# A change to a kernel

A Trainium2 kernel in raw Bass. Each change is traced through the code before it is run; then its result is given, and at the end why.

## The inputs

From the reference program:

~~~python
D_MODEL = 1024
BATCH = 1
SEQ = 256
DEPTH = 1
HEAD_DIM = 64
DIL_GROUPS = ((128, 1), (512, 4), (2048, 16))
DIL_HEADS = 4
DIL_WIDTH = len(DIL_GROUPS) * DIL_HEADS * HEAD_DIM
DIL_OUT = DIL_HEADS * HEAD_DIM
SWA_Q_HEADS = 16
SWA_KV_HEADS = 2
SWA_REP = SWA_Q_HEADS // SWA_KV_HEADS
SWA_WINDOW = 128
SWA_Q_WIDTH = SWA_Q_HEADS * HEAD_DIM
SWA_KV_WIDTH = SWA_KV_HEADS * HEAD_DIM
N_ALIBI_HEADS = SWA_Q_HEADS + len(DIL_GROUPS) * DIL_HEADS
ATTN_BLOCK = 128
SPLIT_SIZES = (DIL_WIDTH, DIL_WIDTH, DIL_WIDTH, SWA_Q_WIDTH, SWA_KV_WIDTH, SWA_KV_WIDTH, D_MODEL, D_MODEL)
SPLIT_POINTS = tuple(sum(SPLIT_SIZES[:i + 1]) for i in range(len(SPLIT_SIZES) - 1))
IN_COLS = sum(SPLIT_SIZES)
N_EXPERTS = 32
TOP_K = 4
D_FF = 1024
SWIGLU_LIMIT = 7.0
SWIGLU_ALPHA = 1.702
MOE_BLOCK = 128
LN_EPS = 1e-5
DEEPNORM_ALPHA = (2 * DEPTH) ** 0.25
DEEPNORM_BETA = (8 * DEPTH) ** -0.25
NEG_INF = -1e30
DEPTH_2 = 2
GRID_W = 64
CTX_LEN = 256
N_MIXERS = 2
CHUNK = 128
A_HEADS = 8
def setup_inputs(seed=0):
    out = dict(first_inputs(seed))
    for name, value in second_inputs(seed + 1).items():
        if name != "x":
            out[name + "_2"] = value
    return out
def setup_inputs(seed=0):
    import zlib
    import numpy as np
    out = dict(_drawn_inputs(seed))
    spreads = {}
    factors = {'sinks': 4.695,
     'b_gate': 6.561,
     'b_up': 8.0,
     'b_down': 4.538,
     'ctx_2': 4.363,
     'c_ctx_2': 5.753,
     'b_mod_2': 4.662,
     'a_norm_g_2': 27.799,
     'a_norm_b_2': 30.034,
     'a_b_s_2': 35.668,
     'b_w_gate_2': 4.322,
     'b_gate_bias_2': 8.0,
     'b_gn_g_2': 64.0}
    for name, (base, spread) in spreads.items():
        noise = np.random.default_rng([zlib.crc32(name.encode()), seed]).standard_normal(out[name].shape)
        drawn = base * np.exp(spread * noise) if base else spread * noise
        out[name] = __import__('jax').numpy.asarray(drawn.astype(out[name].dtype))
    for name, factor in factors.items():
        out[name] = (out[name] * factor).astype(out[name].dtype)
    return out
~~~

## The kernel

This version passes the check below. Parts that the changes do not touch are left out, as marked.

~~~python
from contextlib import ExitStack
import numpy as np
import concourse.bass as bass
from concourse import mybir
F32 = mybir.dt.float32
U32 = mybir.dt.uint32
I32 = mybir.dt.int32
ALU = mybir.AluOpType
ACT = mybir.ActivationFunctionType
AX = mybir.AxisListType
P = 128
D = 1024
KT = D // P
T = 256
TT = T // P
HD = 64
EPS = 1e-5
DIL_HEADS, DIL_GROUPS, SWA_PAIRS = 4, 3, 8
N_SLOPES = 28
SLOPES = [float(np.float32(2.0 ** (-8.0 * (h + 1) / N_SLOPES))) for h in range(N_SLOPES)]
Q_A, K_A, Q_B, K_B, V_T, GATE = 0, 6, 12, 20, 21, 28
V_COLS = 896
N_IN = 11
ALPHA1 = 2.0 ** 0.25
FAR = -1e34
NE, TOPK, SLOTS = 32, 4, 64
PASSES = T // SLOTS
# ... lines 28 to 33 stand in the diff
LOWEST = -3.0e38
SLOT = KT * 512
NSLOT = 6
class Marks:
    def __init__(self, nc, ctx):
        self.nc, self.ctx, self.sems, self.n, self.spare = nc, ctx, {}, {}, []
    def __call__(self, name):
        if name not in self.sems:
            self.sems[name] = self.spare.pop() if self.spare else self.ctx.enter_context(self.nc.semaphore(name))
# ... lines 43 to 47 left out
            def _(sp):
                for name in names:
                    sp.sem_clear(self.sems[name])
# ... lines 51 to 53 left out
    def up(self, ins, name, by=1):
# ... lines 55 to 60 left out
    def __call__(self, ins, name=None):
# ... lines 62 to 64 left out
class Banks:
    def __init__(self, marks):
        self.marks, self.used = marks, [0] * 8
    def plan(self, names, banks):
        table = {}
        for i, name in enumerate(names):
            bank = banks[i % len(banks)]
            table[name] = (bank, self.used[bank])
            self.used[bank] += 1
        return table
    def wait_free(self, pe, where):
        bank, nth = where
        if nth:
            pe.wait_ge(self.marks(f"bank_free{bank}"), nth)
    def fill(self, ins, where):
        ins.then_inc(self.marks(f"bank_full{where[0]}"), 1)
    def wait_full(self, eng, where):
        eng.wait_ge(self.marks(f"bank_full{where[0]}"), where[1] + 1)
    def free(self, ins, where):
        ins.then_inc(self.marks(f"bank_free{where[0]}"), 1)
    def free_chained(self, eng, ins, where):
        ins.then_inc(self.marks(f"bank_free{where[0]}"), 1)
        eng.wait_ge(self.marks(f"bank_free{where[0]}"), where[1] + 1)
class Ring:
    def __init__(self, marks, mem, chunks):
        self.marks, self.mem, self.chunks, self.sent = marks, mem, chunks, 0
        self.at = {}
        for n, (name, _, _) in enumerate(chunks):
            self.at.setdefault(name, n)
    def load(self, sp, end):
        for n in range(self.sent, min(end, len(self.chunks))):
            slot, nth = n % NSLOT, n // NSLOT
            _, src, size = self.chunks[n]
            if nth:
                sp.wait_ge(self.marks(f"chunk_used{slot}"), nth)
            sp.dma_start(self.mem[:, slot, 0:size], src).then_inc(self.marks(f"chunk_in{slot}"), 16)
        self.sent = max(self.sent, min(end, len(self.chunks)))
    def upto(self, name, count):
        return self.at[name] + count + NSLOT
    def wait(self, pe, name, i=0):
        n = self.at[name] + i
        pe.wait_ge(self.marks(f"chunk_in{n % NSLOT}"), 16 * (n // NSLOT + 1))
        return self.mem[:, n % NSLOT, :].rearrange("p (k j) -> p k j", k=KT)
    def used(self, ins, name, i=0):
        ins.then_inc(self.marks(f"chunk_used{(self.at[name] + i) % NSLOT}"), 1)
def products(nc, out, pairs):
    for i, (lhs, rhs) in enumerate(pairs):
        last = nc.tensor.matmul(out, lhs, rhs, start=i == 0, stop=i == len(pairs) - 1)
    return last
class Memory:
    def __init__(self, nc, ctx):
        def sb(name, shape, dtype=F32):
            return ctx.enter_context(nc.sbuf_tensor("sb_" + name, shape, dtype))
        self.ring = sb("ring", [P, NSLOT, SLOT])
        self.arena = sb("arena", [P, 16384])
        self.H = sb("H", [P, 4, D])
        self.X = sb("X", [P, 4, D])
# ... lines 122 to 131 left out
        self.ps = ctx.enter_context(nc.psum_tensor("ps", [P, 8, 512], F32))
    def const(self, name):
        a, n = CONST_AT[name]
        return self.consts[:, a:a + n]
    def part(self, start, *dims):
        size = int(np.prod(dims))
        flat = self.arena[:, start:start + size]
        names = "abcd"[:len(dims)]
        if len(dims) == 1:
            return flat
        return flat.rearrange(f"p ({' '.join(names)}) -> p {' '.join(names)}",
                              **{n: d for n, d in zip(names, dims)})
# ... lines 144 to 165 left out
    for block, (at, nk) in enumerate(((0, 128), (128, 256))):
# ... lines 167 to 172 left out
def attention(nc, d, m, M, banks, ring):
# ... lines 174 to 179 left out
    rows = m.H[:, :, :].rearrange("p a b -> p (a b)")
    xT = rows[:, 0:2048].rearrange("p (k t) -> p k t", k=KT)
    sc = rows[:, 2048:2048 + 2 * 772].rearrange("p (u c) -> p u c", u=2)
    spare = m.X[:, 2:4, :].rearrange("p a b -> p (a b)")
    dist = spare[:, 0:1536].rearrange("p (k c) -> p k c", k=4)
    sinks = spare[:, 1536:1552]
    X = m.X
    ident = m.const("ident")
    units = [("dil", h, b) for b in range(TT) for h in range(DIL_HEADS)]
    units += [("swa", t, b) for b in range(TT) for t in range(SWA_PAIRS)]
    def blocks(unit):
        return (DIL_GROUPS if unit[0] == "dil" else 2), unit[2] + 1
# ... lines 192 to 201 stand in the diff
            ring.load(sp, 2)
# ... lines 203 to 208 stand in the diff
        def _(pe):
            pe.wait_ge(M("xT_in"), 16)
            def channel_tile(chunk, j, out):
                return products(nc, out, [(w[:, k, j * P:(j + 1) * P], xT[:, k, :]) for k in range(KT)])
            w = ring.wait(pe, "w_in", 0)
            for n in range(10):
                if n and n % 2 == 0:
                    w = ring.wait(pe, "w_in", n // 2)
# ... lines 217 to 221 left out
                if n % 2:
                    pe.wait_ge(M(f"bank_full{where[0]}"), where[1] + 1)
                    pe.sem_inc(M(f"chunk_used{(ring.at['w_in'] + n // 2) % NSLOT}"), 1)
            w = ring.wait(pe, "w_in", 5)
# ... lines 226 to 228 left out
            for i in range(4):
                t, piece = i % 2, i // 2
                if i == 2:
                    w = ring.wait(pe, "w_in", 6)
# ... lines 233 to 238 left out
                if t:
                    pe.wait_ge(M(f"bank_full{where[0]}"), where[1] + 1)
                    pe.sem_inc(M(f"chunk_used{(ring.at['w_in'] + 5 + piece) % NSLOT}"), 1)
            for n in range(8):
                if n % 2 == 0:
                    w = ring.wait(pe, "w_in", 7 + n // 2)
# ... lines 245 to 249 left out
                if n % 2:
                    pe.wait_ge(M(f"bank_full{where[0]}"), where[1] + 1)
                    pe.sem_inc(M(f"chunk_used{(ring.at['w_in'] + 7 + n // 2) % NSLOT}"), 1)
            def scores(u):
# ... lines 254 to 258 left out
                for g in range(blocks(units[u])[0]):
                    if kind == "dil":
                        rows_ = slice((h % 2) * HD, (h % 2) * HD + HD)
                        qt, kt = Q_A + 2 * g + h // 2, K_A + 2 * g + h // 2
                    else:
                        rows_ = slice(g * HD, (g + 1) * HD)
                        qt, kt = Q_B + h, K_B
                    at = g * nk if kind == "dil" else g * 512
# ... lines 267 to 275 stand in the diff
                n_seg, nb = blocks(unit)
                turned = m.ps[:, 4:6, :].rearrange("p a b -> p (a b)")
                pe.wait_ge(M("probs_ready"), u + 1)
                if u:
                    pe.wait_ge(M("probsT_ready"), u)
                stride = nb * P + (1 if unit[0] == "swa" else 0)
                for g in range(n_seg):
                    for kb in range(nb):
                        at = g * stride + kb * P
                        i = g * nb + kb
                        last = nc.tensor.transpose(turned[:, i * P:(i + 1) * P], sc[:, u % 2, at:at + P], ident)
# ... lines 287 to 292 stand in the diff
                kind, h, b = unit
                for g in range(n_seg):
                    for kb in range(nb):
                        i = g * nb + kb
                        if kind == "dil":
                            rows_ = slice((h % 2) * HD, (h % 2) * HD + HD)
                            col, start, stop = g * 256 + h * HD, i == 0, i == n_seg * nb - 1
                        else:
                            rows_ = slice(g * HD, (g + 1) * HD)
                            col, start, stop = 768 + g * HD, kb == 0, kb == nb - 1
# ... lines 303 to 305 left out
            wa = ring.wait(pe, "w_proj_a", 0)
            wa = ring.mem[:, ring.at["w_proj_a"] % NSLOT, 0:2048].rearrange("p (k j) -> p k j", k=2)
            pe.wait_ge(M("o_ready"), len(units))
            for i in range(KT):
                if i % 4 == 0:
                    wb = ring.wait(pe, "w_proj_b", i // 4)
# ... lines 312 to 318 left out
                if j == 3:
                    pe.wait_ge(M(f"bank_full{where[0]}"), where[1] + 1)
                    pe.sem_inc(M(f"chunk_used{(ring.at['w_proj_b'] + i // 4) % NSLOT}"), 1)
                    if i == KT - 1:
                        pe.sem_inc(M(f"chunk_used{ring.at['w_proj_a'] % NSLOT}"), 1)
            pe.wait_ge(M("merged_ready"), KT)
            for i in range(4):
                half, t = i // 2, i % 2
                w = ring.wait(pe, "w_out", half)
                where = gx["x", i]
                banks.wait_free(pe, where)
                last = products(nc, m.ps[:, where[0], :], [(gates[:, k, t * P:(t + 1) * P], w[:, k, :]) for k in range(KT)])
                banks.fill(last, where)
                if t:
                    pe.wait_ge(M(f"bank_full{where[0]}"), where[1] + 1)
# ... lines 334 to 339 stand in the diff
                is_q = n < 3 or n >= 6
                ins = nc.scalar.activation(qk[:, 2 * n:2 * n + 2, :].rearrange("p a b -> p (a b)"), m.ps[:, where[0], :],
                                           ACT.Copy, scale=HD ** -0.5 if is_q else 1.0)
                banks.free_chained(act, ins, where)
                act.sem_inc(M("qkv_ready"), 1)
            where = gp["kb", 0]
            banks.wait_full(act, where)
            banks.free_chained(act, nc.scalar.activation(qk[:, K_B, :], m.ps[:, where[0], 0:T], ACT.Copy), where)
            act.sem_inc(M("qkv_ready"), 1)
            for i in range(4):
# ... lines 350 to 354 left out
                act.sem_inc(M("qkv_ready"), 1)
            for n in range(8):
# ... lines 357 to 360 left out
                act.sem_inc(M("gates_ready"), 1)
            def exps(u):
# ... lines 363 to 366 left out
                for s in range(n):
                    part = sc[:, u % 2, s * width:(s + 1) * width]
                    ins = nc.scalar.activation(part, part, ACT.Exp, bias=m.stats[:, 4 + 2 * (u % 2) + s:5 + 2 * (u % 2) + s],
                                               accum_out=m.stats[:, 8 + 2 * (u % 2) + s:9 + 2 * (u % 2) + s])
                ins.then_inc(M("exp_done"), 1)
            def turn(u):
                n_seg, nb = blocks(units[u])
                act.wait_ge(M("probsT_done"), u + 1)
                if u >= 2:
                    banks.wait_full(act, go["o", u - 2])
                n = n_seg * nb * P
# ... lines 378 to 388 stand in the diff
            dve.wait_ge(M("dist_in"), 32)
            def biased(u):
                kind, h, b = units[u]
                nk = P * (b + 1)
# ... lines 393 to 398 left out
                for g in range(n_seg):
                    if kind == "dil":
                        kindd, slope, col, src = 1 + g, SLOPES[16 + 4 * g + h], g * nk, g * nk
                    else:
                        kindd, slope, col, src = 0, SLOPES[8 * g + h], g * (nk + 1), g * 512
                        nc.vector.tensor_copy(sc[:, u % 2, col + nk:col + nk + 1], sinks[:, 8 * g + h:8 * g + h + 1]).then_inc(M("sink_set"), 1)
# ... lines 405 to 426 left out
            def out_of(u):
# ... lines 428 to 430 left out
                if kind == "dil":
                    rows_, tile = slice((h % 2) * HD, (h % 2) * HD + HD), h // 2
                else:
                    rows_, tile = slice(0, P), 2 + h
                ins = nc.vector.tensor_copy(oT[rows_, tile, b * P:(b + 1) * P], m.ps[rows_, where[0], 0:P])
                banks.free_chained(dve, ins, where)
                dve.sem_inc(M("o_ready"), 1)
# ... lines 438 to 447 left out
            for i in range(KT):
                where = gm["m", i]
                banks.wait_full(dve, where)
                ins = nc.vector.tensor_tensor(tmp, m.ps[:, where[0], :].rearrange("p (a b) -> p a b", a=2), both[:, :, i, :], ALU.mult)
# ... lines 452 to 455 left out
            for i in range(4):
# ... lines 457 to 460 left out
                ins = nc.vector.scalar_tensor_tensor(out=part, in0=part, scalar=ALPHA1, in1=m.ps[:, where[0], :], op0=ALU.mult, op1=ALU.add)
# ... lines 462 to 466 left out
def norm_dve(nc, dve, step, m, M, x, n, out=None):
# ... lines 468 to 483 left out
def load_rows(sp, M, m, sources):
    for i, src in enumerate(sources):
        sp.dma_start(row(m, i), src.to_broadcast([P, D])).then_inc(M("rows_in"), 16)
# ... lines 487 to 517 left out
def route(nc, d, m, M, banks, ring):
# ... lines 519 to 521 left out
    turn = banks.plan([("t", i) for i in range(4)], [4, 5, 6, 7])
    small = banks.plan([("logit", t) for t in range(TT)] + [("place", t) for t in range(TT)] + ["total", "gT"], [0, 1, 2, 3])
    with nc.Block() as block:
        @block.sync
        def _(sp):
            load_rows(sp, M, m, [d["lns"][i:i + 1, :] for i in range(4)])
            for dst, src in ((x.router, d["router_w"]), (x.router_b[0:1, :], d["router_b"]), (x.b_gate[0:NE, :], d["b_gate"]),
# ... lines 529 to 534 stand in the diff
            for i in range(4):
                t, half = i // 2, i % 2
                where = turn["t", i]
                banks.wait_free(pe, where)
                pe.wait_ge(M("y_ready"), t + 1)
                for k in range(4):
                    c = (4 * half + k) * P
                    last = nc.tensor.transpose(m.ps[:, where[0], k * P:(k + 1) * P], m.X[:, t, c:c + P], ident)
# ... lines 543 to 545 left out
            for t in range(TT):
                where = small["logit", t]
                banks.wait_free(pe, where)
                pairs = [(x.yT[:, k, t * P:(t + 1) * P], x.router[:, k, :]) for k in range(KT)]
# ... lines 550 to 552 left out
            for t in range(TT):
                where = small["place", t]
                banks.wait_free(pe, where)
                pairs = [(m.const("ones"), x.chosen[:, s, :]) for s in range(t)] + [(m.const("upto"), x.chosen[:, t, :])]
# ... lines 557 to 566 left out
        def _(act):
            for t in range(TT):
                norm_act(nc, act, m, M, n0 + t + 1)
            for i in range(4):
                t, half = i // 2, i % 2
                where = turn["t", i]
                banks.wait_full(act, where)
                ins = nc.scalar.activation(x.yT[:, 4 * half:4 * half + 4, t * P:(t + 1) * P],
                                           m.ps[:, where[0], :].rearrange("p (k c) -> p k c", k=4), ACT.Copy)
                banks.free_chained(act, ins, where)
                act.sem_inc(M("yT_ready"), 1)
            for t in range(TT):
                act.wait_ge(M("top_ready"), t + 1)
                nc.scalar.activation(x.exp[:, 0:TOPK], x.exp[:, 0:TOPK], ACT.Exp).then_inc(M("top_exp"), 1)
        @block.vector
        def _(dve):
            step = Chain(M, dve, "dve_step")
            dve.wait_ge(M("rows_in"), m.rows_sent)
            for t in range(TT):
                X = m.X[:, t, :]
# ... lines 587 to 590 left out
            for t in range(TT):
# ... lines 592 to 613 left out
                dve.sem_inc(M("gates_known"), 1)
            step(nc.vector.memset(x.place, -1.0))
            for t in range(TT):
                where = small["place", t]
                banks.wait_full(dve, where)
                ins = nc.vector.tensor_tensor(x.place[:, t, 0:NE], m.ps[:, where[0], 0:NE], x.chosen[:, t, :], ALU.mult)
# ... lines 620 to 629 left out
def moe(nc, d, m, M, banks, ring):
# ... lines 631 to 642 left out
    def at(p, e, base=0):
# ... lines 644 to 655 left out
    with nc.Block() as block:
        @block.sync
        def _(sp):
            with sp.Fori(1, NE) as e:
                for c in range(PER_EXPERT):
                    sp.wait_ge(M(used_base[c]), e + nth[c])
                    sp.dma_start(m.ring[:, slot[c], :], d["moe"][bass.ds(e, 1), c, :, :].rearrange("e p j -> (e p) j"))\
                        .then_inc(M(load_base[c]), 16)
            ring.sent = ch0 + PER_EXPERT * NE
            def body(p):
                if p == 1:
                    for c in range(PER_EXPERT):
                        sp.wait_ge(M(used_base[c]), NE + nth[c])
                with sp.Fori(0, NE) as e:
                    for c in range(PER_EXPERT):
                        sp.wait_ge(M(f"more_used{c}"), e + ((p - 1) * NE + 1))
                        sp.dma_start(m.ring[:, slot[c], :], d["moe"][bass.ds(e, 1), c, :, :].rearrange("e p j -> (e p) j"))\
                            .then_inc(M(f"more_in{c}"), 16)
                if p == PASSES - 1:
                    for c in range(PER_EXPERT):
                        sp.wait_ge(M(f"more_used{c}"), (PASSES - 1) * NE + 1)
            overflow(sp, body)
            ring.load(sp, ch0 + PER_EXPERT * NE + NSLOT)
        @block.tensor
        def _(pe):
# ... lines 681 to 692 left out
            def scatter():
                for n in range(2):
                    rows = slice(n * SLOTS, (n + 1) * SLOTS)
# ... lines 696 to 706 left out
            def one_pass(p):
                arrived = lambda c, e: pe.wait_ge(M(load_base[c] if p == 0 else f"more_in{c}"),
                                                  16 * (e + nth[c] + 1) if p == 0 else 16 * (at(p, e) + 1))
                used = lambda ins, c: ins.then_inc(M(used_base[c] if p == 0 else f"more_used{c}"), 1)
# ... lines 711 to 733 left out
                        last = nc.tensor.transpose(m.ps[:, 6, j * P:(j + 1) * P], x.h[:, j * P:(j + 1) * P], m.const("ident"))
# ... lines 735 to 739 left out
                        last = nc.tensor.matmul(m.ps[:, 4, t * P:(t + 1) * P], x.weigh[:, t, :], m.const("ident"), start=True, stop=True)
# ... lines 741 to 755 left out
        def _(act):
            def xe_out(p, count):
                act.wait_ge(M(name("gather_done", p)), count)
                nc.scalar.activation(x.xe.rearrange("p a b -> p (a b)"), m.ps[:, 7, :], ACT.Copy).then_inc(M(name("xe_ready", p)), 1)
            def one_pass(p):
                primed(act, p, "weighT_ready", "ye_ready")
                xe_out(p, picked(p, 0, 1))
                with act.Fori(0, NE) as e:
# ... lines 764 to 767 left out
                    nc.scalar.activation(x.hT.rearrange("p a b c -> p (a b c)"), m.ps[:, 6, :], ACT.Copy).then_inc(M(name("hT_ready", p)), 1)
                    act.wait_ge(M(name("added", p)), at(p, e, 2))
                    act.wait_ge(M(name("weigh_turned", p)), at(p, e, 2))
                    nc.scalar.activation(x.weighT, m.ps[:, 4, 0:T], ACT.Copy).then_inc(M(name("weighT_ready", p)), 1)
                    act.wait_ge(M(used_base[5] if p == 0 else "more_used5"), e + nth[5] + 1 if p == 0 else at(p, e, 2))
                    nc.scalar.activation(x.ye, m.ps[:, 6, :], ACT.Copy).then_inc(M(name("ye_ready", p)), 1)
# ... lines 774 to 778 left out
        def _(dve):
# ... lines 780 to 788 left out
                nc.vector.tensor_copy(x.select[0:NE, :], m.const("ident")[0:NE, bass.ds(e, 1)].to_broadcast([NE, SLOTS]))\
# ... lines 790 to 828 left out
            for t in range(TT):
                X = m.X[:, t, :]
                step(nc.vector.scalar_tensor_tensor(out=X, in0=X, scalar=ALPHA1,
                                                    in1=m.ps[:, 2 * t:2 * t + 2, :].rearrange("p a b -> p (a b)"), op0=ALU.mult, op1=ALU.add))
# ... lines 833 to 888 stand in the diff
    hT = m.part(0, KT, tiles * P)
    plan = banks.plan([(t, n) for t in range(tiles) for n in range(2)], list(range(8)))
    base = M.n.get("h_ready_now", 0)
    with nc.Block() as block:
        @block.sync
        def _(sp):
            load_rows(sp, M, m, [mod_row(d, layer, s, w) for s in range(tiles // 2) for w in (scale, shift)])
            if (layer, scale) == (1, SCALE1):
                ring.load(sp, ring.at["b_w_in"] + NSLOT)
        @block.vector
        def _(dve):
            step = Chain(M, dve, "dve_step")
            dve.wait_ge(M("rows_in"), m.rows_sent)
            for t in range(tiles):
                step(nc.vector.tensor_tensor(m.H[:, t, :], m.X[:, t, :], row(m, 2 * (t // 2)), ALU.mult))
                step(nc.vector.tensor_tensor(m.H[:, t, :], m.H[:, t, :], row(m, 2 * (t // 2) + 1), ALU.add), "h_ready_now")
        @block.tensor
        def _(pe):
            for t in range(tiles):
                pe.wait_ge(M("h_ready_now"), base + t + 1)
                for n in range(2):
                    where = plan[t, n]
                    banks.wait_free(pe, where)
                    for k in range(4):
                        last = nc.tensor.transpose(m.ps[:, where[0], k * P:(k + 1) * P],
                                                   m.H[:, t, (4 * n + k) * P:(4 * n + k + 1) * P], m.const("ident"))
                    banks.fill(last, where)
        @block.scalar
        def _(act):
            for t in range(tiles):
                for n in range(2):
                    where = plan[t, n]
                    banks.wait_full(act, where)
                    ins = nc.scalar.activation(hT[:, 4 * n:4 * n + 4, t * P:(t + 1) * P],
                                               m.ps[:, where[0], :].rearrange("p (k c) -> p k c", k=4), ACT.Copy)
                    banks.free(ins, where)
def residual(nc, d, m, M, banks, sums, layer, gate, which, tiles, out=None):
# ... lines 926 to 929 left out
    with nc.Block() as block:
        @block.sync
        def _(sp):
            load_rows(sp, M, m, [mod_row(d, layer, 0, gate), mod_row(d, layer, tiles // 2 - 1, gate),
                                 d["ln_g"][2 * layer + which:2 * layer + which + 1, :], d["ln_b"][2 * layer + which:2 * layer + which + 1, :]])
            if out is not None:
                view = out.rearrange("a (t p) c -> p (a t) c", p=P)
                for t in range(tiles):
                    sp.wait_ge(M("x_done"), base + t + 1)
                    sp.dma_start(view[:, t, :], m.X[:, t, :]).then_inc(M("stored"), 16)
                sp.wait_ge(M("stored"), 16 * tiles)
        @block.scalar
        def _(act):
            for t in range(tiles):
                norm_act(nc, act, m, M, n0 + t + 1)
        @block.vector
        def _(dve):
            step = Chain(M, dve, "dve_step")
            dve.wait_ge(M("rows_in"), m.rows_sent)
            for t in range(tiles):
                X = m.X[:, t, :]
                for n in range(2):
                    where = sums[t, n]
                    banks.wait_full(dve, where)
                    half = slice(n * 512, (n + 1) * 512)
                    ins = nc.vector.tensor_tensor(tmp[:, half], m.ps[:, where[0], :], row(m, t // 2)[:, half], ALU.mult)
                    banks.free_chained(dve, ins, where)
                step(nc.vector.scalar_tensor_tensor(out=X, in0=X, scalar=ALPHA2, in1=tmp, op0=ALU.mult, op1=ALU.add))
                norm_dve(nc, dve, step, m, M, X, n0 + t + 1)
                step(nc.vector.tensor_tensor(X, X, row(m, 2), ALU.mult))
                step(nc.vector.tensor_tensor(X, X, row(m, 3), ALU.add), "x_done")
def chunk_mlp(nc, d, m, M, banks, ring):
# ... lines 962 to 974 left out
    with nc.Block() as block:
        @block.sync
        def _(sp):
            sp.dma_start(w_s, d["a_w_s"]).then_inc(M("mlp_in"), 16)
            sp.dma_start(b_s, d["a_b_s"]).then_inc(M("mlp_in"), 16)
            load_rows(sp, M, m, [d["a_norm"][i:i + 1, :] for i in range(2)])
            ring.load(sp, ring.at["w_q0"] + 2 + NSLOT - FREE_SLOTS)
# ... lines 982 to 1010 left out
                        last = nc.tensor.transpose(m.ps[:, where[0], k * P:(k + 1) * P], u[:, t, c:c + P], m.const("ident"))
# ... lines 1012 to 1047 left out
        def _(dve):
# ... lines 1049 to 1057 left out
            for t in range(tiles):
                dve.wait_ge(M("z_ready"), 3 * tiles + t + 1)
                for n in range(2):
# ... lines 1061 to 1063 left out
                    bias = b_s[:, 4 * n:4 * n + 4].rearrange("p (h c) -> p h c", c=1).to_broadcast([P, 4, P])
                    ins = nc.vector.tensor_tensor(tmp[:, half].rearrange("p (h c) -> p h c", h=4),
# ... lines 1066 to 1074 left out
def scores(nc, d, m, M, banks, ring, layer, tiles):
# ... lines 1076 to 1081 left out
    groups = [(t, p, i) for t in range(tiles) for i in range(2) for p in range(2)]
    sc = banks.plan(groups, [4, 5, 6, 7])
    L = f"_{layer}"
    with nc.Block() as block:
        @block.sync
        def _(sp):
            sp.dma_start(keys, d["keys"][layer]).then_inc(M("keys_in"), 16)
            ring.load(sp, ring.at[f"w_q{layer}"] + 2 + NSLOT - FREE_SLOTS)
        @block.tensor
        def _(pe):
# ... lines 1092 to 1103 left out
            for t, p, i in groups:
# ... lines 1105 to 1108 left out
                rows_ = slice(p * HD, (p + 1) * HD)
# ... lines 1110 to 1114 left out
        def _(act):
            for h in range(PH):
                where = q["q", h]
                banks.wait_full(act, where)
                banks.free_chained(act, nc.scalar.activation(qT[:, h, :], m.ps[:, where[0], 0:tok], ACT.Copy), where)
                act.sem_inc(M("qT_ready" + L), 1)
            by_pair = out[:, 0:tiles * PAIRS * SCORES].rearrange("p (i a k) -> p i a k", a=2, k=SCORES // 2)
            for t, p, i in groups:
                where = sc[t, p, i]
                banks.wait_full(act, where)
                pair = t * PAIRS + 2 * i
                banks.free(nc.scalar.activation(by_pair[:, pair:pair + 2, p, :], m.ps[:, where[0], :].rearrange("p (i k) -> p i k", i=2),
                                                ACT.Copy), where)
        @block.vector
        def _(dve):
            at = tiles * PAIRS * SCORES
            dve.wait_ge(M("qT_ready" + L), PH)
            nc.vector.memset(out[:, at:at + SCORES], 0.0).then_inc(M("list_ended"), 1)
            dve.wait_ge(M("list_ended"), layer + 1)
class Search:
    def __init__(self, nc, dve, m, M, total):
        self.nc, self.dve, self.m, self.M, self.n, self.total = nc, dve, m, M, 0, total
        at = (4 * PAIRS + 1) * SCORES
        def part(size):
            nonlocal at
            at += size
            return pair_scores(m)[:, at - size:at]
# ... lines 1142 to 1156 left out
        for ins in instructions:
# ... lines 1158 to 1160 left out
    def stage(self, n, scores_at, exp_count):
# ... lines 1162 to 1198 left out
        elif n in (14, 15):
            half, rows_ = n - 14, 2 * PK
# ... lines 1201 to 1226 left out
def peer(nc, d, m, M, banks, layer, tiles, first):
# ... lines 1228 to 1231 left out
    pairs = PH // 2
    slots = PH * PK
    with nc.Block() as block:
        @block.gpsimd
        def _(pool):
            for t in range(tiles):
                with pool.Fori(0, pairs) as i:
                    for hh in range(2):
                        done = i * 2 * PK + ((first + t) * slots + hh * PK)
                        pool.wait_ge(M("idx_ready"), i * 2 + ((first + t) * PH + layer + hh + 1))
                        for lot in range(PK // LOT):
                            for table, bufs, free, arrived in ((d[f"u{layer}"], u_buf, "u_free", "u_in"),
                                                               (d[f"v{layer}"], v_buf, "v_free", "v_in")):
                                for j in range(LOT):
                                    k = lot * LOT + j
                                    b = k % BUFS
                                    pool.wait_ge(M(free), done + k + 1)
                                    pool.sem_inc(M("gather_ticket"), 1)
                                    pool.indirect_dma_start(bufs[b], None, table, bass.IndirectOffsetOnAxis(cur[hh][:, k:k + 1], 0))\
                                        .then_inc(M(f"{arrived}{b}"), 16)
        @block.vector
        def _(dve):
# ... lines 1254 to 1264 left out
            for t in range(tiles):
                with dve.Fori(0, pairs) as i:
                    done = searched + t * PAIRS + 1
                    following = Search(nc, dve, m, M, lambda n: i * SEARCH_STEPS + (done * SEARCH_STEPS + n))
                    def stage(n):
# ... lines 1270 to 1338 left out
def gla(nc, d, m, M, banks, ring):
# ... lines 1340 to 1348 left out
    H = m.H[:, :, :].rearrange("p a b -> p (a b)")
# ... lines 1350 to 1385 left out
    with nc.Block() as block:
        @block.sync
        def _(sp):
            sp.dma_start(w_gl, d["b_w_gl"]).then_inc(M("gla_in"), 16)
            sp.dma_start(w_gate[0:RANK + 1, :, :], d["b_w_gate"]).then_inc(M("gla_in"), 16)
            sp.dma_start(gn, d["b_gn_g"].to_broadcast([P, D])).then_inc(M("gla_in"), 16)
            ring.load(sp, ring.at["b_w_out"] + 2 + NSLOT)
        @block.tensor
        def _(pe):
# ... lines 1395 to 1399 left out
            for n, job in enumerate(jobs):
# ... lines 1401 to 1404 left out
                if kind in ("kT", "qT"):
                    for half in range(2):
                        col = (2 * i + half) * P
# ... lines 1408 to 1439 left out
                    banks.fill(nc.tensor.matmul(m.ps[:, where[0], :], m.const(("after", "before")[j]), g[:, t, j, :], start=True, stop=True), where)
            where = sufs["decay"]
            banks.wait_free(pe, where)
            for t in range(tiles):
                for j in range(2):
                    for h in range(GH):
                        col = (j * GH + h) * 8 + 2 * t
# ... lines 1447 to 1461 left out
            for h in range(GH):
# ... lines 1463 to 1472 left out
                for s in range(8):
                    for j in range(2):
                        t, c = steps[j][s]
                        rows_ = slice(c * CH, (c + 1) * CH)
# ... lines 1477 to 1497 left out
                        last = nc.tensor.transpose(m.ps[:, where[0], c * P:(c + 1) * P], o[:, t, at:at + P], m.const("ident"))
# ... lines 1499 to 1579 left out
        def _(dve):
# ... lines 1581 to 1583 left out
            for n, (t, j) in enumerate([(t, j) for t in range(tiles) for j in range(2)]):
# ... lines 1585 to 1589 left out
                ins = nc.vector.scalar_tensor_tensor(out=a, in0=z, scalar=-1.0, in1=low, op0=ALU.mult, op1=ALU.max)
                banks.free_chained(dve, ins, where)
                dve.sem_inc(M("abs_ready"), 1)
# ... lines 1593 to 1604 left out
            def masked(h):
# ... lines 1606 to 1611 left out
                for j in range(2):
                    part = a[:, j * T:(j + 1) * T].rearrange("p (t i) -> p t i", t=TT)
                    mask = m.const(("fwd", "bwd")[j]).rearrange("p (o i) -> p o i", o=1).to_broadcast([P, TT, P])
                    ins = nc.vector.tensor_tensor(part, part, mask, ALU.mult)
# ... lines 1616 to 1620 left out
            for h in range(GH):
                if h + 1 < GH:
                    masked(h + 1)
                for s in range(7):
                    for j in range(2):
# ... lines 1626 to 1635 left out
                        else:
                            col = (j * GH + h) * 8 + 2 * t + c
                            ins = nc.vector.scalar_tensor_tensor(out=new, in0=S[:, j, (s - 1) % 2, :], scalar=decay[:, col:col + 1], in1=kv_,
                                                                 op0=ALU.mult, op1=ALU.add)
                        banks.free_chained(dve, ins, there)
                        dve.sem_inc(M(f"state_ready{j}"), 1)
# ... lines 1642 to 1652 left out
LASTING = ("bank_", "chunk_", "dve_step", "rows_in", "variance_ready", "std_ready", "consts_in")
def program(nc, d, out):
    with ExitStack() as ctx:
        m = Memory(nc, ctx)
        d = dict(d, mod=nc.dram_tensor("mod_rows", [2, 2, 6 * D], F32, kind="Internal").ap())
# ... lines 1658 to 1669 stand in the diff
        chunks += [("b_w_in", d["b_w_in"][n], SLOT) for n in range(6)]
        chunks += [("b_w_out", d["b_w_out"][n], SLOT) for n in range(2)]
        chunks += [("w_q1", d["w_q"][1, n], SLOT) for n in range(2)]
        ring = Ring(M, m.ring, chunks)
        attention(nc, d, m, M, banks, ring)
# ... lines 1675 to 1681 stand in the diff
        modulate(nc, d, m, M, banks, ring, 0, SCALE2, SHIFT2, 4)
        scores(nc, d, m, M, banks, ring, 0, 4)
        sums = peer(nc, d, m, M, banks, 0, 4, 0)
        residual(nc, d, m, M, banks, sums, 0, GATE2, 1, 4)
        modulate(nc, d, m, M, banks, ring, 1, SCALE1, SHIFT1, 4)
        sums = gla(nc, d, m, M, banks, ring)
        residual(nc, d, m, M, banks, sums, 1, GATE1, 0, 2)
        modulate(nc, d, m, M, banks, ring, 1, SCALE2, SHIFT2, 2)
# ... lines 1690 to 1692 left out
def chunked(w):
    lead = w.shape[:-2]
    n = w.shape[-1] // 512
    w = w.reshape(*lead, KT, P, n, 512)
    k = len(lead)
    return np.ascontiguousarray(w.transpose(*range(k), k + 2, k + 1, k, k + 3)).reshape(*lead, n, P, KT * 512)
# ... lines 1699 to 1702 left out
def layout(i):
# ... lines 1704 to 1708 left out
    out = {
# ... lines 1710 to 1714 left out
        "w_out": chunked(i["w_out"][0]),
# ... lines 1716 to 1718 left out
        "router_w": i["router_w"][0].reshape(KT, P, NE).transpose(1, 0, 2),
        "router_b": i["router_b"],
        "b_gate": i["b_gate"][0],
        "b_up": i["b_up"][0],
# ... lines 1723 to 1730 stand in the diff
        "a_norm": np.stack([i["a_norm_g_2"][0], i["a_norm_b_2"][0]]),
        "a_w_s": i["a_w_s_2"][0].transpose(2, 0, 1),
        "a_b_s": i["a_b_s_2"][0].T,
        "a_w_out": chunked(i["a_w_out_2"][0]),
        "b_w_in": chunked(np.concatenate([i["b_w_in_2"][0][:, a:b] for a, b in ((512, 1024), (1024, 2048), (0, 512), (2048, 3072))], 1)),
        "b_w_gl": i["b_w_in_2"][0][:, 3072:].reshape(KT, P, 2 * RANK).transpose(1, 0, 2),
# ... lines 1737 to 1761 left out
~~~

## The check

Each version is built for the chip and then run in the instruction-level simulator with its race detector on. The run must end, and the outputs must be finite and agree with the reference within bounds. A version can fail by a data race, a semaphore race, a deadlock, NaN or inf, wrong values, a read of memory that it has not written, or a refusal by the build. The simulator fills memory that was never written with NaN and refuses most reads of bytes that still belong to an earlier tile. The race detector takes semaphore waits and drains, with what follows from them, as order. Queue order serves between TensorE's matmuls and transposes, except in the row-tile case below; on another engine it does not order a compute instruction's write after an earlier compute instruction's read, whatever the distance. It also counts as data races, when nothing orders them, two engines on one PSUM bank and 32-partition quadrant, reads included; two matmuls from different row tiles of one tiling mode into one bank and quadrant; and two Pool instructions in which different Q7 cores both read or both write the same 16 partitions, the cores being counted from each operand's start partition. A wait on an engine's compute instruction covers its earlier compute instructions. Most reads of SBUF or PSUM bytes last written under another tensor's name are refused, padding included.

## Change 1, to the kernel above

~~~diff
--- before.py
+++ after.py
@@ -28,6 +28,7 @@
 PER_EXPERT = 6
 LIMIT, SW_ALPHA = 7.0, 1.702
 ALPHA2 = 4.0 ** 0.25
+SHIFT1, SCALE1, GATE1, SHIFT2, SCALE2, GATE2 = range(6)
 PH, PK, NKEY = 8, 16, 128
 GH, DK, DV, RANK, TAU = 4, 128, 256, 16, 16.0
 CH = 64
@@ -192,10 +193,27 @@
     proj = [("qk", n) for n in range(10)] + [("kb", 0)] + [("v", i) for i in range(4)]
     proj += [("gate", n) for n in range(8)]
     gp = banks.plan(proj, [0, 1, 2, 3])
-    go = banks.plan([("o", u) for u in range(len(units))], [6, 7])
+    go = banks.plan([("o", u) for u in range(len(units))], [6])
     gm = banks.plan([("m", i) for i in range(KT)], [0, 1, 2, 3])
     gx = banks.plan([("x", i) for i in range(4)], [4, 5, 6, 7])
+    c = rows[:, 3592:3608].rearrange("p (k s) -> p k s", k=KT)
+    silu_c = rows[:, 3608:3624].rearrange("p (k s) -> p k s", k=KT)
+    bias = m.part(15872, 512)
+    stage = rows[:, 0:1024].rearrange("p (a b) -> p a b", a=2)
+    n_mod = 2 * 6 * D // (4 * 512)
+    assert len(units) == 4 * n_mod
+    mods = banks.plan([("mod", i) for i in range(n_mod)], [7])
     with nc.Block() as block:
+        @block.gpsimd
+        def _(pool):
+            for i in range(n_mod):
+                pool.wait_ge(M("mod_staged"), i + 1)
+                for g in range(4):
+                    col = (4 * (i % (n_mod // 2)) + g) * 512
+                    pool.dma_start(d["mod"][i // (n_mod // 2), :, col:col + 512], stage[32 * g:32 * g + 2, i % 2, :])\
+                        .then_inc(M(f"mod_out{i % 2}"), 16)
+            for i in range(2):
+                pool.wait_ge(M(f"mod_out{i}"), 64 * (n_mod // 2))
         @block.sync
         def _(sp):
             sp.dma_start(xT, d["xT"]).then_inc(M("xT_in"), 16)
@@ -203,6 +221,8 @@
             sp.dma_start(m.consts[:, :], d["consts"]).then_inc(M("consts_in"), 16)
             sp.dma_start(dist, d["dist"]).then_inc(M("dist_in"), 16)
             sp.dma_start(sinks, d["sinks"].to_broadcast([P, 16])).then_inc(M("dist_in"), 16)
+            sp.dma_start(c, d["c"]).then_inc(M("c_in"), 16)
+            sp.dma_start(bias[0:4 * n_mod, :], d["b_mod"]).then_inc(M("c_in"), 16)
             sp.dma_start(X[:, 0:TT, :], d["x"].rearrange("(t p) c -> p t c", p=P)).then_inc(M("x_in"), 16)
             ring.load(sp, ring.upto("w_out", 2))
         @block.tensor
@@ -267,9 +287,26 @@
                     last = nc.tensor.matmul(out[:, at:at + nk], qk[rows_, qt, b * P:(b + 1) * P],
                                             qk[rows_, kt, 0:nk], start=True, stop=True)
                 last.then_inc(M("scores_done"), 1)
+            def modulation(u):
+                i, quarter = u // 4, u % 4
+                where = mods["mod", i]
+                w = ring.wait(pe, "w_mod", u).rearrange("p k j -> p (k j)").rearrange("p (k j) -> p k j", k=2)
+                if quarter == 0:
+                    banks.wait_free(pe, where)
+                    for g in range(4):
+                        nc.tensor.matmul(m.ps[32 * g:32 * g + 2, where[0], :], ident[0:4 * n_mod, 4 * i + g:4 * i + g + 1].to_broadcast([4 * n_mod, 2]),
+                                         bias[0:4 * n_mod, :], start=True, stop=False, skip_group_check=True)
+                for k in range(2):
+                    for g in range(4):
+                        last = nc.tensor.matmul(m.ps[32 * g:32 * g + 2, where[0], :], silu_c[:, 2 * quarter + k, :],
+                                                w[:, k, g * 512:(g + 1) * 512], start=False, stop=quarter == 3 and k == 1,
+                                                skip_group_check=True)
+                ring.used(last, "w_mod", u)
             pe.wait_ge(M("qkv_ready"), 15)
             pe.wait_ge(M("consts_in"), 16)
             pe.wait_ge(M("gates_ready"), 8)
+            pe.wait_ge(M("c_in"), 32)
+            pe.wait_ge(M("silu_ready"), 1)
             scores(0)
             scores(1)
             for u, unit in enumerate(units):
@@ -287,6 +324,7 @@
                 last.then_inc(M("probsT_done"), 1)
                 if u + 2 < len(units):
                     scores(u + 2)
+                modulation(u)
                 pe.wait_ge(M("probsT_ready"), u + 1)
                 where = go["o", u]
                 banks.wait_free(pe, where)
@@ -334,6 +372,8 @@
                     pe.sem_inc(M(f"chunk_used{(ring.at['w_out'] + half) % NSLOT}"), 1)
         @block.scalar
         def _(act):
+            act.wait_ge(M("c_in"), 32)
+            nc.scalar.activation(silu_c, c, ACT.Silu).then_inc(M("silu_ready"), 1)
             for n in range(10):
                 where = gp["qk", n]
                 banks.wait_full(act, where)
@@ -378,11 +418,28 @@
                 nc.scalar.activation(pT[:, u % 2, :, :].rearrange("p a b -> p (a b)")[:, 0:n],
                                      m.ps[:, 4:6, :].rearrange("p a b -> p (a b)")[:, 0:n], ACT.Copy)\
                     .then_inc(M("probsT_ready"), 1)
+            def mod_out(i):
+                n = ring.at["w_mod"] + 4 * i + 3
+                act.wait_ge(M(f"chunk_used{n % NSLOT}"), n // NSLOT + 1)
+                if i >= 2:
+                    act.wait_ge(M(f"mod_out{i % 2}"), 64 * (i // 2))
+                where = mods["mod", i]
+                for g in range(4):
+                    which = (4 * (i % (n_mod // 2)) + g) // 2
+                    rows_ = slice(32 * g, 32 * g + 2)
+                    last = nc.scalar.activation(stage[rows_, i % 2, :], m.ps[rows_, where[0], :], ACT.Copy,
+                                                bias=1.0 if which in (SCALE1, SCALE2) else 0.0)
+                banks.free(last, where)
+                act.wait_ge(M(f"bank_free{where[0]}"), where[1] + 1)
+                act.sem_inc(M("mod_staged"), 1)
             exps(0)
             for u in range(len(units)):
                 if u + 1 < len(units):
                     exps(u + 1)
                 turn(u)
+                if u % 4 == 0 and u:
+                    mod_out(u // 4 - 1)
+            mod_out(n_mod - 1)
         @block.vector
         def _(dve):
             step = Chain(M, dve, "dve_step")
@@ -529,6 +586,8 @@
                              (x.b_up[0:NE, :], d["b_up"]), (x.b_down[0:NE, :], d["b_down"])):
                 sp.dma_start(dst, src).then_inc(M("router_in"), 16)
             ring.load(sp, ring.at["moe"] + NSLOT)
+            sp.dma_start(m.X[:, 2:4, :], d["ctx"].rearrange("(t p) c -> p t c", p=P)).then_inc(M("ctx_in"), 16)
+            sp.wait_ge(M("ctx_in"), 16)
         @block.tensor
         def _(pe):
             ident = m.const("ident")
@@ -833,56 +892,6 @@
                 norm_dve(nc, dve, step, m, M, X, n0 + t + 1)
                 step(nc.vector.tensor_tensor(X, X, row(m, 2), ALU.mult))
                 step(nc.vector.tensor_tensor(X, X, row(m, 3), ALU.add))
-SHIFT1, SCALE1, GATE1, SHIFT2, SCALE2, GATE2 = range(6)
-def modulations(nc, d, m, M, banks, ring):
-    bias = m.part(0, 2, 6 * D)
-    c = m.H[:, 0, 0:KT * 2].rearrange("p (k s) -> p k s", k=KT)
-    sc = m.H[:, 0, 16:16 + KT * 2].rearrange("p (k s) -> p k s", k=KT)
-    stage = m.H[0:2, 1:4, :].rearrange("p a (b c) -> p (a b) c", b=2)
-    n_stage = 6
-    groups = [(layer, n) for layer in range(2) for n in range(12)]
-    plan = banks.plan(groups, [0, 1, 2, 3])
-    with nc.Block() as block:
-        @block.sync
-        def _(sp):
-            sp.dma_start(c, d["c"]).then_inc(M("c_in"), 16)
-            sp.dma_start(bias[0:1, :, :], d["b_mod"].rearrange("(o l) n -> o l n", o=1)).then_inc(M("c_in"), 16)
-            sp.dma_start(m.X[:, 2:4, :], d["ctx"].rearrange("(t p) c -> p t c", p=P)).then_inc(M("ctx_in"), 16)
-            for layer in range(2):
-                for n in range(12):
-                    i = 12 * layer + n
-                    ring.load(sp, ring.at["w_mod0"] + i + NSLOT)
-                    sp.wait_ge(M("mod_staged"), i + 1)
-                    sp.dma_start(d["mod"][layer, :, n * 512:(n + 1) * 512], stage[:, i % n_stage, :]).then_inc(M(f"mod_out{i % n_stage}"), 16)
-            for i in range(n_stage):
-                sp.wait_ge(M(f"mod_out{i}"), 16 * (len(groups) // n_stage))
-            sp.wait_ge(M("ctx_in"), 16)
-        @block.tensor
-        def _(pe):
-            pe.wait_ge(M("c_in"), 32)
-            pe.wait_ge(M("silu_c"), 1)
-            for layer, n in groups:
-                w = ring.wait(pe, "w_mod0", 12 * layer + n)
-                where = plan[layer, n]
-                banks.wait_free(pe, where)
-                pairs = [(m.const("ones")[0:1, 0:2], bias[0:1, layer, n * 512:(n + 1) * 512])]
-                pairs += [(sc[:, k, :], w[:, k, :]) for k in range(KT)]
-                banks.fill(products(nc, m.ps[0:2, where[0], :], pairs), where)
-                pe.wait_ge(M(f"bank_full{where[0]}"), where[1] + 1)
-                pe.sem_inc(M(f"chunk_used{(ring.at['w_mod0'] + 12 * layer + n) % NSLOT}"), 1)
-        @block.scalar
-        def _(act):
-            act.wait_ge(M("c_in"), 32)
-            nc.scalar.activation(sc, c, ACT.Silu).then_inc(M("silu_c"), 1)
-            for i, (layer, n) in enumerate(groups):
-                where = plan[layer, n]
-                banks.wait_full(act, where)
-                if i >= n_stage:
-                    act.wait_ge(M(f"mod_out{i % n_stage}"), 16 * (i // n_stage))
-                ins = nc.scalar.activation(stage[:, i % n_stage, :], m.ps[0:2, where[0], :], ACT.Copy,
-                                           bias=1.0 if n // 2 in (SCALE1, SCALE2) else 0.0)
-                banks.free_chained(act, ins, where)
-                act.sem_inc(M("mod_staged"), 1)
 def mod_row(d, layer, stream, which):
     return d["mod"][layer, stream:stream + 1, which * D:(which + 1) * D]
 def modulate(nc, d, m, M, banks, ring, layer, scale, shift, tiles):
@@ -1658,12 +1667,11 @@
         M = Marks(nc, ctx)
         banks = Banks(M)
         chunks = [("w_in", d["w_in"][n], SLOT) for n in range(N_IN)]
+        chunks += [("w_mod", d["w_mod"][n], SLOT) for n in range(24)]
         chunks += [("w_proj_a", d["w_proj_a"], 2 * D)]
         chunks += [("w_proj_b", d["w_proj_b"][n], SLOT) for n in range(2)]
         chunks += [("w_out", d["w_out"][n], SLOT) for n in range(2)]
         chunks += [("moe", d["moe"][n // PER_EXPERT, n % PER_EXPERT], SLOT) for n in range(PER_EXPERT * NE)]
-        for layer in range(2):
-            chunks += [(f"w_mod{layer}", d["w_mod"][layer, n], SLOT) for n in range(12)]
         chunks += [("a_w_in", d["a_w_in"][n], SLOT) for n in range(4)]
         chunks += [("a_w_out", d["a_w_out"][n], SLOT) for n in range(2)]
         chunks += [("w_q0", d["w_q"][0, n], SLOT) for n in range(2)]
@@ -1675,7 +1683,6 @@
         route(nc,d,m,M,banks,ring)
         moe(nc,d,m,M,banks,ring)
         M.retire(LASTING)
-        modulations(nc, d, m, M, banks, ring)
         modulate(nc, d, m, M, banks, ring, 0, SCALE1, SHIFT1, 4)
         sums = chunk_mlp(nc, d, m, M, banks, ring)
         residual(nc, d, m, M, banks, sums, 0, GATE1, 0, 4)
@@ -1723,8 +1730,8 @@
         "b_down": i["b_down"][0],
         "c": np.stack([i["c_2"][0], i["c_ctx_2"]]).reshape(2, KT, P).transpose(2, 1, 0),
         "ctx": i["ctx_2"][0],
-        "w_mod": chunked(i["w_mod_2"]),
-        "b_mod": i["b_mod_2"],
+        "w_mod": i["w_mod_2"].reshape(2, 4, 2, P, 3, 2048).transpose(0, 4, 1, 3, 2, 5).reshape(24, P, SLOT),
+        "b_mod": i["b_mod_2"].reshape(24, 512),
         "ln_g": i["ln_g_2"].reshape(4, D),
         "ln_b": i["ln_b_2"].reshape(4, D),
         "a_w_in": chunked(np.concatenate([i["a_w_in_2"][0][:, D:], i["a_w_in_2"][0][:, :D]], 1)),
~~~

### Trace

1. The hunks in order.
 - The constants `SHIFT1..GATE2` move to the top of the file.
 - `go` shrinks from banks 6 and 7 to bank 6. New views `c`, `silu_c`, `stage` (in H) and `bias` (in the arena) appear, with `n_mod` and a bank plan `mods` on bank 7.
 - A Pool block stores staged rows to `d["mod"]` and uses `mod_staged`, `mod_out0` and `mod_out1`.
 - SP adds two loads on `c_in`.
 - PE adds `modulation(u)`, waits on `c_in` and `silu_ready`, and a call in each unit.
 - ACT adds the Silu and `mod_out(i)`.
 - `route` loads `ctx` into X[:, 2:4].
 - The block `modulations` is removed with its waits, and the `w_mod` chunks move after `w_in`.
 - `w_mod` and `b_mod` are laid out anew.

2. Counts. `units` holds 2·4 = 8 dilated and 2·8 = 16 windowed entries, 24 in all. `n_mod` is 2·6·1024 / 2048 = 6, and the assertion 24 == 4·6 holds.

3. Views in H. H has 4096 columns per partition. `sc` ends at 2048 + 1544 = 3592, `c` takes 3592 to 3608, and `silu_c` 3608 to 3624. `stage` takes 0 to 1024, inside `xT` (0 to 2048). Could a stage write meet a projection matmul still reading `xT`? The first `mod_out` is at u = 4 on ACT, after ACT has evacuated the projections, whose bank waits cover PE's earlier reads. That closes. `bias` takes arena columns 15872 to 16384, exactly to the end; the other arena views of `attention` are in lines left out, so overlap there cannot be decided.

4. Layout. `w_mod` index is layer·12 + (i % 3)·4 + quarter = 4i + quarter = u. For u = 13, i = 3 and quarter = 1, which is layer 1, piece 0, and rows 256 to 511; `silu_c[:, 2 * quarter + k, :]` takes k tiles 2 and 3, the same rows. `b_mod` row 4i + g is layer i // 3, column (4(i % 3) + g)·512, matching the Pool store. `which` is that 512-column index halved, since each vector has 1024 columns. The values agree.

5. PE operands. The bias matmul uses K = 24 and M = 2, with outputs at partitions 32g, legal column tiles. Each of the four starts clears only its own quadrant: the Trainium skill (PSUM) states that a `first_mm` clears the bank on the quadrants written, and groups in different quadrants are independent. Both the K = 24 and K = 128 matmuls start at row 0, so no two different row tiles of one tiling mode meet in a quadrant.

6. Chunks. `w_mod` starts at chunk 11 and unit u reads chunk 11 + u. For u = 0 the slot is 11 % 6 = 5 with value 16·2. SP reaches it after chunk 5's `chunk_used5` is 1, which PE raises at the end of projection chunk 5. The weight for unit 0 therefore arrives, and `ring.wait` passes.

7. Bank plans, by hand and in program order. `Banks.plan` records `(bank, self.used[bank])` and then adds one. `attention` is the first phase after `banks = Banks(M)`.
 - `gp` and `gm` use banks 0 to 3 only.
 - `go` is now `[6]`: counts 0 to 23 on bank 6.
 - `gx = banks.plan([("x", i) for i in range(4)], [4, 5, 6, 7])`: (4,0), (5,0), (6,24) and, for x3, (7,0).
 - `mods = banks.plan(..., [7])` is called after `gx`, so `mods["mod", 0]` is (7,1), then (7,2), to (7,6).

 The question is whether the numbers on bank 7 follow the order of use in time. The `x3` product comes at the end of PE's program, yet it holds count 0; the modulations come during the units and hold 1 to 6.

8. First trip on PE, u = 0. After scores, transposes and `scores(2)`, `modulation(0)` has quarter 0 and runs `banks.wait_free(pe, where)` with `where = (7, 1)`. The code is `if nth: pe.wait_ge(self.marks(f"bank_free{bank}"), nth)`, so PE waits for `bank_free7` ≥ 1.

9. Who can raise `bank_free7`? One source is `banks.free(last, where)` in `mod_out`. `mod_out(0)` runs on ACT at u = 4 and first waits for `chunk_used` of chunk 11 + 3 = 14, raised by `modulation(3)` on PE. That lies behind the blocked wait. The other is the release of `gx["x", 3]`, whose PE product needs `o_ready` of 24 and `merged_ready` of 8, again behind the blocked wait. Units no longer raise it, as `go` left bank 7.

10. Could an unseen plan in lines 174 to 179 change this? An earlier plan on bank 7 would only raise both counts by the same amount; the modulation would still require one more release than had happened, because x3's release stands just ahead of it. The wait stays unsatisfied.

11. The passing code is not hit because there `go` was on [6, 7] and planned before `gx`, giving x3 the count 12, after 12 unit releases. Plan order and time order agreed.

12. What stops behind it: PE is stuck at u = 0 before the output matmuls, DVE waits for `go["o", 0]`, ACT waits for `probsT_done` of unit 1, Pool waits for `mod_staged`, and SP waits for used chunks. No engine can move another.

13. The remaining places, briefly. Pool stores read `stage` after `mod_staged`, which ACT raises only after its own wait on `bank_free`; reuse waits for `mod_out` of 64 per two trips, four DMAs of 16. The `ctx` load goes into X[:, 2:4] after the attention block, where `dist` is dead. `d["mod"]` is drained by Pool's final waits, 64·3 per slot. None of these is reached past the first unit.

14. Weighing. The wait on `bank_free7` ≥ 1 is unsatisfiable on every schedule, at the first modulation. The undecided arena overlap is only possible. The forecast is a hang: PE waits for a release that only later PE work can bring about.

Verdict before the run: it deadlocks (chance of passing: 3 in 100).

### Result

The version deadlocked.

~~~text
DeadlockException: Deadlock detected!
simulate(): machine quiescent with 44 timeline(s) still parked — deadlock:
  core 0 I-122: parked on SemWait { wait: SyncWait { sync_type: semaphore, id: 119, ant_name: Some("chunk_used5"), wait_mode: sem_ge_imm, wait_value: Some(2), wait_reg: None }, receive_overhead_ns: 0 }
  core 0 I-1397: parked on SemWait { wait: SyncWait { sync_type: semaphore, id: 133, ant_name: Some("probsT_done"), wait_mode: sem_ge_imm, wait_value: Some(2), wait_reg: None }, receive_overhead_ns: 8 }
  core 0 I-1610: parked on SemWait { wait: SyncWait { sync_type: semaphore, id: 137, ant_name: Some("bank_full6"), wait_mode: sem_ge_imm, wait_value: Some(1), wait_reg: None }, receive_overhead_ns: 7 }
  core 0 I-53: parked on SemWait { wait: SyncWait { sync_type: semaphore, id: 100, ant_name: Some("mod_staged"), wait_mode: sem_ge_imm, wait_value: Some(1), wait_reg: None }, receive_overhead_ns: 8 }
  core 0 I-583: parked on SemWait { wait: SyncWait { sync_type: semaphore, id: 135, ant_name: Some("bank_free7"), wait_mode: sem_ge_imm, wait_value: Some(1), wait_reg: None }, receive_overhead_ns: 29 }
[cut]
~~~

## Trying a fix

Steps 7 to 9 found it: the parked `bank_free7` ≥ 1 is PE's wait at (7,1), behind x3's unused (7,0). Plan `mods` before `gx`. The same bookkeeping slips again: `modulation` never fills bank 7, so x3, now (7,6), would lack six of seven `bank_full7` counts.

~~~diff
--- before.py
+++ after.py
@@ -196,5 +196,4 @@
     go = banks.plan([("o", u) for u in range(len(units))], [6])
     gm = banks.plan([("m", i) for i in range(KT)], [0, 1, 2, 3])
-    gx = banks.plan([("x", i) for i in range(4)], [4, 5, 6, 7])
     c = rows[:, 3592:3608].rearrange("p (k s) -> p k s", k=KT)
     silu_c = rows[:, 3608:3624].rearrange("p (k s) -> p k s", k=KT)
@@ -204,4 +203,5 @@
     assert len(units) == 4 * n_mod
     mods = banks.plan([("mod", i) for i in range(n_mod)], [7])
+    gx = banks.plan([("x", i) for i in range(4)], [4, 5, 6, 7])
     with nc.Block() as block:
         @block.gpsimd
@@ -302,5 +302,10 @@
                                                 w[:, k, g * 512:(g + 1) * 512], start=False, stop=quarter == 3 and k == 1,
                                                 skip_group_check=True)
-                ring.used(last, "w_mod", u)
+                if quarter == 3:
+                    banks.fill(last, where)
+                    banks.wait_full(pe, where)
+                    pe.sem_inc(M(f"chunk_used{(ring.at['w_mod'] + u) % NSLOT}"), 1)
+                else:
+                    ring.used(last, "w_mod", u)
             pe.wait_ge(M("qkv_ready"), 15)
             pe.wait_ge(M("consts_in"), 16)
@@ -420,6 +425,5 @@
                     .then_inc(M("probsT_ready"), 1)
             def mod_out(i):
-                n = ring.at["w_mod"] + 4 * i + 3
-                act.wait_ge(M(f"chunk_used{n % NSLOT}"), n // NSLOT + 1)
+                banks.wait_full(act, mods["mod", i])
                 if i >= 2:
                     act.wait_ge(M(f"mod_out{i % 2}"), 64 * (i // 2))
~~~

Modulations now hold counts 0 to 5 on bank 7 and x3 holds 6, in order of use. Each group raises `bank_full7` once and `bank_free7` once, so x3 waits for six releases and its full count reaches 7. The new PE wait is on its own matmul, so it cannot close a cycle. The main risk is an overlap of `bias` or `stage` with views in left-out lines, which the hang may have hidden. Chance of passing: 80 in 100.

The patched version passed the check.

The pass bears out the two parts together: the waits on bank 7 can now be met, and `x3` gets its full count. No run had the reordered plans alone, so the need for the fill is recounted, not shown; the patched version was not run on a chip. The patch cures the fault and keeps the change. At each quarter 3, PE now waits for its own matmul before it goes on.

## Why change 1 failed

The deciding rule is the code's: `Banks.plan` numbers a bank's uses in the order of the calls, and `wait_free` waits for as many releases as that number, so plan order must be order of use. Before the change, the units' plan put their own uses of bank 7 ahead of x3's.

The second rule, recounted and not run alone, is that `wait_full` counts every planned use before its own, so each planned use that a later wait counts has to raise the full count as well as the free one.

A chip would hang too, since the semaphore waits are the program's own; the Trainium skill (debugging hangs) names unsatisfiable waits as a cause.

The trace in hindsight. Steps 7 to 9 decided it and hold, and the parked engines are those of step 12.

The trace missed that `modulation` never raised the full count of bank 7. Step 13 went through the remaining places without it, although `mods` counts six uses of that bank and a later `wait_full` would have waited for all of them.

Step 3 left the overlap of `bias` with other arena views open, because those lines are left out. The patched version keeps `m.part(15872, 512)` and passes, which settles that doubt for the check. Step 10 argued about unseen plans; the awaited value, the lowest at which `wait_free` waits at all, fits no earlier use of bank 7.

To carry over. When a change adds a user of a bank whose free counts are numbered by the order of the plan calls, moves one in time or takes one away, check that on each bank this order is the order of use in time, and that every user whose count others build on raises both the full and the free semaphore.
